# A change to a kernel

A Trainium2 kernel in raw Bass. Each change is traced through the code before it is run; then its result is given, and at the end why.

## The inputs

From the reference program:

~~~python
D_MODEL = 2048
BATCH = 1
SEQ = 512
DEPTH = 1
N_MEM = 256
MEM_HEADS = 4
MEM_HEAD_DIM = 128
MEM_WIDTH = MEM_HEADS * MEM_HEAD_DIM
MLA_HEADS = 8
QK_NOPE = 128
QK_ROPE = 64
V_HEAD = 128
Q_LORA = 512
KV_LORA = 512
ROPE_THETA = 10000.0
MAX_POS_OFFSET = 4096
Q_BLOCK = 128
MLA_WIDTH = MLA_HEADS * V_HEAD
LRU_WIDTH = 1024
LRU_BLOCKS = 8
LRU_BLOCK_DIM = LRU_WIDTH // LRU_BLOCKS
CONV_WIDTH = 4
CONV_PAD_LEFT = 2
LRU_C = 8.0
MIX_WIDTH = MLA_WIDTH + LRU_WIDTH
SPLIT_CQ = Q_LORA
SPLIT_CKV = SPLIT_CQ + KV_LORA
SPLIT_KPE = SPLIT_CKV + QK_ROPE
SPLIT_LRUX = SPLIT_KPE + LRU_WIDTH
IN_WIDTH = SPLIT_LRUX + LRU_WIDTH
PEER_HEADS = 8
N_KEYS = 128
N_EXPERTS = N_KEYS * N_KEYS
PEER_QUERY = 256
PEER_HALF = PEER_QUERY // 2
PEER_TOPK = 16
TOKEN_BLOCK = 128
DN_ALPHA = (2.0 * DEPTH) ** 0.25
DN_BETA = (8.0 * DEPTH) ** -0.25
LN_EPS = 1e-5
RMS_EPS = 1e-6
kernel_name = "hybrid_mla_rglru_peer_encoder"
~~~

The reference program's inputs, by name, type and shape:

~~~text
x: float32 [1, 512, 2048]
mem: float32 [1, 256, 2048]
positions: int32 [1, 512]
in_ln_g: float32 [2048]
in_ln_b: float32 [2048]
w_in: float32 [1, 2048, 3136]
q_norm_g: float32 [1, 512]
w_uq: float32 [1, 512, 1536]
kv_norm_g: float32 [1, 512]
w_ukv: float32 [1, 512, 2048]
conv_w: float32 [1, 4, 1024]
conv_b: float32 [1, 1024]
lru_wa: float32 [1, 2, 8, 128, 128]
lru_ba: float32 [1, 2, 1024]
lru_wx: float32 [1, 2, 8, 128, 128]
lru_bx: float32 [1, 2, 1024]
lru_lambda: float32 [1, 2, 1024]
attn_out_g: float32 [1, 1024]
lru_out_g: float32 [1, 1024]
w_out: float32 [1, 2048, 2048]
ln1_g: float32 [1, 2048]
ln1_b: float32 [1, 2048]
w_mq: float32 [1, 2048, 512]
w_mk: float32 [1, 2048, 512]
w_mv: float32 [1, 2048, 512]
w_mo: float32 [1, 512, 2048]
ln2_g: float32 [1, 2048]
ln2_b: float32 [1, 2048]
w_pq: float32 [1, 2048, 2048]
sub_keys1: float32 [1, 128, 128]
sub_keys2: float32 [1, 128, 128]
peer_u: float32 [1, 16384, 2048]
peer_v: float32 [1, 16384, 2048]
ln3_g: float32 [1, 2048]
ln3_b: float32 [1, 2048]
~~~

## The kernel

This version passes the check below. Parts that the changes do not touch are left out, as marked.

~~~python
import math
from contextlib import ExitStack
import numpy as np
import concourse.bass as bass
from concourse import mybir
F32 = mybir.dt.float32
I32 = mybir.dt.int32
U32 = mybir.dt.uint32
ALU = mybir.AluOpType
ACT = mybir.ActivationFunctionType
AX = mybir.AxisListType.X
P = 128
# ... lines 13 to 20 left out
ROPE = 64
# ... lines 22 to 25 left out
NK = 128
TOPK = 16
HK = PH * TOPK
# ... lines 29 to 56 left out
DB = 2
DT = DB * P
ET = 4
CH = 2 * TOPK
HC = 2
TG = 32
PW = 2 * TW
SLOTS = 4
TILES = [40, 32, 32, 24]
FIRST = [sum(TILES[:g]) for g in range(4)]
GCAP = max(TILES)
U_AHEAD = 4
PQ_AFTER = [2, 5, 8, 11]
TURN_AFTER = 17
ONEHOT_FROM = 19
RSTEPS = 2 * HK // 4
HALVES_BEFORE = 39
ROWS_BEFORE = HALVES_BEFORE // 2 + 1
POSITIONS = sum(TILES) - TILES[0] + sum(TILES)
def half_pos(k):
    n = k - HALVES_BEFORE
    return 1 + n if n < 4 else 5 + (n - 4) * (POSITIONS - 8) // (2 * RSTEPS - HALVES_BEFORE - 4)
ROUTE_POS = {8: 2, 15: 3}
W_UNITS = ([f"mix0.{h}.{c}" for h in range(2) for c in QUAD] + ["mix2.0a", "b0.q", "mix2.0", "mix2.1a"]
           + [f"b0.wo{c}" for c in QUAD] + ["mix2.1", "b0.pq0", "b0.pq1", "mix231.2", "mix231.3", "mix31.0", "mix31.1", "b0.pq2", "d.q", "b0.pq3a", "b0.pq3"] + [f"d.wo{c}" for c in QUAD]
           + ["b1.q", "d.pq0", "d.pq1a"] + [f"b1.wo{c}" for c in QUAD] + ["d.pq1", "d.pq2", "d.pq3"])
PART_UNITS = {"mix2.0a": 3, "mix2.0": 1, "mix2.1a": 1, "mix2.1": 3,
              "b0.pq3a": 1, "b0.pq3": 3, "d.pq1a": 1, "d.pq1": 3}
for _t in range(TILES[0]):
    W_UNITS.append(f"U0.{_t}")
    if _t in PQ_AFTER:
        W_UNITS.append(f"b1.pq{PQ_AFTER.index(_t)}")
W_UNITS += [f"U1.{_t}" for _t in range(U_AHEAD)]
for _g in range(4):
    W_UNITS += [f"V{_g}.{c}.{l}" for c in QUAD for l in range(TILES[_g] // ET)]
    if _g < 3:
# ... lines 93 to 104 stand in the diff
    if unit[:4] == "mix0":
        return 2
    return 1 if unit[0] in "UV" or ".wo" in unit else 4
W_AT, _n = {}, 0
for _u in W_UNITS:
    _n += pairs_of(_u)
    W_AT[_u] = _n
PE_STEPS = ([f"b0.x1T{q}" for q in QUAD] + ["b0.qT", "b0.sc", "b0.pT", "b0.pv"] + [f"b0.x2T{q}" for q in QUAD]
            + ["b0.pqT0", "b0.key0", "b0.pqT1", "b0.key1"] + [f"d.x1T{g}" for g in range(4)] + ["b0.pqT2"]
            + [f"d.x1T{g}" for g in range(4, 8)] + ["b0.key2", "d.sc0", "d.sc1", "d.pT0", "b0.pqT3", "d.pT1", "b0.key3",
                                                    "d.pv"]
            + [f"b1.x1T{q}" for q in QUAD] + [f"d.x2T{g}" for g in range(4)] + ["b1.qT", "b1.sc"]
            + [f"d.x2T{g}" for g in range(4, 8)]
            + ["b1.pT", "d.key0.0", "d.key0.1", "b1.pv", "d.key1.0", "d.key1.1", "d.key2.0", "d.key2.1"]
            + [f"b1.x2T{q}" for q in QUAD] + ["d.key3.0", "d.key3.1"]
            + [f"b1.{n}{c}" for c in QUAD for n in ("pqT", "key")])
PE_AT = {n: k + 1 for k, n in enumerate(PE_STEPS)}
ACT_STEPS = ([f"b0.x1T{q}" for q in QUAD] + ["b0.q", "b0.qT", "b0.exp", "b0.pT", "b0.pv"]
             + [f"b0.x2T{q}" for q in QUAD] + ["b0.pq0", "b0.pqT0", "b0.key0", "b0.pq1", "b0.pqT1", "b0.key1", "b0.pq2"]
             + [f"d.x1T{g}" for g in range(4)] + ["b0.pqT2"] + [f"d.x1T{g}" for g in range(4, 8)]
             + ["b0.key2", "d.q", "d.exp0", "d.exp1", "b0.pq3", "d.pT0", "b0.pqT3", "d.pT1", "b0.key3", "d.pv"]
             + [f"b1.x1T{q}" for q in QUAD] + ["b1.q"] + [f"d.x2T{g}" for g in range(4)] + ["b1.qT"]
             + [f"d.x2T{g}" for g in range(4, 8)] + ["b1.exp", "d.pq0", "b1.pT", "d.key0.0", "d.key0.1", "b1.pv"]
             + ["d.pq1", "d.key1.0", "d.key1.1", "d.pq2", "d.key2.0", "d.key2.1"] + [f"b1.x2T{q}" for q in QUAD]
             + ["d.pq3", "d.key3.0", "d.key3.1"] + [f"b1.{n}{c}" for c in QUAD for n in ("pq", "pqT", "key")])
ACT_AT = {n: k + 1 for k, n in enumerate(ACT_STEPS)}
DVE_STEPS = ([f"mix0.{c}" for c in QUAD] + ["ln1_0", "b0.max", "b0.prob", "mix2.0"]
             + [f"b0.wo{c}" for c in QUAD] + ["b0.x2", "mix2.1"]
             + [f"mix{b}.{c}" for c in (2, 3) for b in (2, 3, 1)] + ["ln1_2"]
             + [f"mix{b}.{c}" for c in (0, 1) for b in (3, 1)] + ["ln1_3", "ln1_1", "d.max0", "d.max1", "d.prob0", "d.prob1"]
# ... lines 135 to 142 stand in the diff
MORE_U, MORE_V = (26, 2 * HALVES_BEFORE - 22), (22, 2 * HALVES_BEFORE - 26)
def buffer_turns(times):
    last, turns = {}, []
    for r in range(4 * RSTEPS):
        open_now = [e for e in range(len(times)) if any(a <= r < b for a, b in times[e])]
        e = min(open_now, key=lambda k: last.get(k, -1))
        turns.append((e, last.get(e)))
        last[e] = r
    return turns
ALWAYS = (0, 4 * RSTEPS)
U_TURNS = buffer_turns([[ALWAYS], [ALWAYS], [MORE_U, (U2_FROM, 4 * RSTEPS)], [EARLY]])
V_TURNS = buffer_turns([[ALWAYS], [ALWAYS], [(V2_FROM, 4 * RSTEPS)], [MORE_V], [EARLY]])
U2_LATE = min(r for r in range(U2_FROM, 4 * RSTEPS) if U_TURNS[r][0] == 2)
U_MORE_LAST = max(r for r in range(U2_FROM) if U_TURNS[r][0] == 2)
V_MORE_LAST = max(r for r in range(V2_FROM) if V_TURNS[r][0] == 3)
def fills(turns, r):
    return sum(1 for k in range(r + 1) if turns[k][0] == turns[r][0])
def chunk_of(j):
    return j // 8 if j < RSTEPS // 2 else 12 + (j - RSTEPS // 2) // 8
class InOrder:
    def __init__(self, eng, sem):
        self.eng, self.sem, self.base, self.k, self.outer = eng, sem, 0, 0, []
    def __call__(self, ins, tick=None):
        ins.then_inc(self.sem, 1)
        self.k += 1
        self.eng.wait_ge(self.sem, self.base + self.k)
        if tick is not None:
            self.eng.sem_inc(tick, 1)
    def enter(self, i, per):
        self.outer.append((self.base + self.k, per))
        self.base, self.k = self.base + self.k + i * per, 0
# ... lines 174 to 177 left out
def build(nc, x, memT, pos, cols_d, w_once, w_mix, w_row, w_feat, wq_pairs, lru_w, keysT, gains, peer_u, peer_v,
          peer_ut, peer_vt, gates_d, out):
    N_ONCE = w_once.shape[0]
    with ExitStack() as ctx:
# ... lines 182 to 238 left out
        G = place("g", GCAP * DT, 32768)
# ... lines 240 to 244 left out
        assert at0[0] == SC2 and 32768 + GCAP * DT <= SC2
# ... lines 246 to 248 left out
        WS = place("gate staging", NK * TG, SC2)
# ... lines 250 to 255 left out
        TI = place("top index", 2 * CH, dt=U32)
        TIF = place("top index as float", 2 * CH)
# ... lines 258 to 270 left out
        IOTA = place("iota", NK)
# ... lines 272 to 276 left out
        TB = arena[:, at0[0]:at0[0] + 3 * DT]
        assert at0[0] + 3 * DT <= ARENA
        COLS = place("cols", NCOL)
        KEYS = place("keys", 2 * NK)
# ... lines 281 to 340 left out
        tb_mm, tb_ev = sem("tb_mm"), sem("tb_ev")
        hots_ready, oh_mm = sem("hots_ready"), sem("oh_mm")
        far_done, plain_ready = sem("far_done"), sem("plain_ready")
        ws_ev, gates_out = sem("ws_ev"), sem("gates_out")
        wd_in = [sem(f"wd_in{e}") for e in range(2)]
        wd_in_late = [sem(f"wd_in_late{e}") for e in range(2)]
# ... lines 347 to 352 left out
        def _(sp):
# ... lines 354 to 414 left out
            pairs(w_feat, 0, 4, "d.q")
            pairs(w_row, PQ + 12, 1, "b0.pq3a")
            pairs(w_row, PQ + 13, 3, "b0.pq3")
            for c in QUAD:
                pairs(w_row, MO + c, 1, f"d.wo{c}")
            pairs(w_row, MQ, 4, "b1.q")
            pairs(w_feat, 4, 4, "d.pq0")
            pairs(w_feat, 8, 1, "d.pq1a")
            for c in QUAD:
                pairs(w_row, MO + c, 1, f"b1.wo{c}")
            pairs(w_feat, 9, 3, "d.pq1")
            for c in (2, 3):
                pairs(w_feat, 4 + 4 * c, 4, f"d.pq{c}")
            def load_gates(q):
                if q >= 2:
                    sp.wait_ge(g_ready, q - 1)
                sp.dma_start(WD[q % 2].rearrange("p (g n) -> p g n", g=DT // TG),
                             gates_d[:, :, q * 8 * TG:(q + 1) * 8 * TG].rearrange("g p n -> p g n")
                             ).then_inc(wd_in[q % 2], 16)
            def store_gates(k):
                sp.wait_ge(ws_ev, 8 * k + 8)
                sp.dma_start(gates_d[k], WS).then_inc(gates_out, 16)
            def beside(p):
                for k in range(DT // TG):
                    if p == ONEHOT_FROM + 2 * k + SLOTS:
                        store_gates(k)
                        if k == DT // TG - 1:
                            sp.wait_ge(gates_out, 16 * (DT // TG))
                            load_gates(0)
                            load_gates(1)
                if p == TILES[0] + 3:
# ... lines 446 to 453 stand in the diff
                        sp.wait_ge(wb_used, W_AT[f"V2.3.{TILES[2] // ET - 1}"])
                        sp.dma_start(GAIN3_G, gains[6:7, :].partition_broadcast(P)).then_inc(gain3_in, 16)
                        sp.dma_start(GAIN3_B, gains[7:8, :].partition_broadcast(P)).then_inc(gain3_in, 16)
                    start += 2 * TILES[g]
            p = 0
            for g in range(4):
                for t in range(U_AHEAD if g == 1 else 0, TILES[g]):
                    pair(peer_ut[FIRST[g] + t], f"U{g}.{t}")
                    if g == 0 and t in PQ_AFTER:
                        c = PQ_AFTER.index(t)
                        pairs(w_row, PQ + 4 * c, 4, f"b1.pq{c}")
                    beside(p)
                    p += 1
                if g == 0:
                    for t in range(U_AHEAD):
                        pair(peer_ut[FIRST[1] + t], f"U1.{t}")
                        beside(p)
                        p += 1
                for c in QUAD:
                    for l in range(TILES[g] // ET):
                        pair(peer_vt[(FIRST[g] // ET + l) * 4 + c], f"V{g}.{c}.{l}")
                        beside(p)
                        p += 1
            sp.wait_ge(y_ready, 1)
            sp.dma_start(out[0:P, :], ACC).then_inc(y_out, 16)
            sp.wait_ge(y_ready, 2)
            sp.dma_start(out[P:2 * P, :], ACC1).then_inc(y_out, 16)
            for b in (2, 3):
                for half in range(2):
                    sp.wait_ge(y_ready, 2 * b + half - 1)
                    cols = slice(half * D // 2, (half + 1) * D // 2)
# ... lines 485 to 487 left out
        def _(pool):
# ... lines 489 to 492 left out
            pool.iota(IOTA, pattern=[[1, NK]], base=0, channel_multiplier=0,
# ... lines 494 to 514 left out
            def load_gates(q):
                pool.wait_ge(g_ready, q - 1)
                pool.dma_start(WD[q % 2].rearrange("p (g n) -> p g n", g=DT // TG),
                               gates_d[:, :, q * 8 * TG:(q + 1) * 8 * TG].rearrange("g p n -> p g n")
                               ).then_inc(wd_in_late[q % 2], 16)
            def u_row(r):
# ... lines 521 to 523 left out
                if r == U2_LATE:
                    pool.wait_ge(gates_out, 16 * (DT // TG))
                elif before is not None:
                    pool.wait_ge(u_free, before + 1)
                elif e == 2:
                    pool.wait_ge(steps_mm, PE_AT["d.pv"])
                elif e == 3:
                    pool.wait_ge(steps_dv, DVE_AT["b0.x2"])
                pool.indirect_dma_start(UB[e], None, peer_u, bass.IndirectOffsetOnAxis(ap=IDX[:, r:r + 1], axis=0)
                                        ).then_inc(u_full[e], 16)
            def v_row(r):
                e, before = V_TURNS[r]
                if before is not None:
                    pool.wait_ge(v_free, before + 1)
                elif e == 1:
                    pool.wait_ge(wb_used, W_AT["mix0.1.3"])
                elif e == 2:
                    pool.wait_ge(sk_free, 16)
                elif e == 3:
                    pool.wait_ge(steps_mm, PE_AT["d.pv"])
                elif e == 4:
                    pool.wait_ge(steps_dv, DVE_AT["b0.x2"])
                pool.indirect_dma_start(VB[e], None, peer_v, bass.IndirectOffsetOnAxis(ap=IDX[:, r:r + 1], axis=0)
                                        ).then_inc(v_full[e], 16)
            for s in range(4):
                u_row(s)
            for j in range(RSTEPS):
                for s in range(4):
                    if j + 1 < RSTEPS:
                        u_row(4 * j + 4 + s)
                    v_row(4 * j + s)
                    if 4 * j + s == EARLY[1] + 2:
                        pool.wait_ge(u_free, EARLY[1])
# ... lines 557 to 563 stand in the diff
        def _(pe):
            def tile_wait(t, ahead=0):
                pe.wait_ge(w_full[t % NW], ahead * (16 // NW) + 16 * (t // NW + 1))
            def tile(t):
                return W[:, (t % NW) * TW:(t % NW + 1) * TW]
            t = 0
            for h in range(MH):
                for half in range(2):
                    tile_wait(t)
                    if h == 0:
                        pe.wait_ge(mem_in[half], 16)
                    for k in range(8):
                        kt = half * 8 + k
                        last = pe.matmul(bank(h, MEM), tile(t)[:, k * P:(k + 1) * P], MEMT[:, kt * MEM:(kt + 1) * MEM],
                                         start=(kt == 0), stop=(kt == KT - 1))
                    last.then_inc(w_used, 1)
                    t += 1
            for j in range(8):
                tile_wait(t)
                for m in range(2):
                    for k in range(2):
                        kt = 2 * j + k
                        last = pe.matmul(bank(4 + m), MEMT[:, kt * MEM + m * P:kt * MEM + (m + 1) * P],
                                         tile(t)[:, k * 512:(k + 1) * 512], start=(kt == 0), stop=(kt == KT - 1))
                last.then_inc(w_used, 1)
                t += 1
            pe.wait_ge(consts2_set, 1)
            for b in range(NB):
                pe.wait_ge(ln0_done, b + 1)
                for q in range(4):
                    n = 4 * b + q
# ... lines 595 to 704 left out
            def turn(m):
# ... lines 706 to 722 left out
            for hp in range(PAIRS):
                for n in range(8):
# ... lines 725 to 730 left out
                    if m >= 2:
                        turn(m - 2)
                    if hp + 1 < PAIRS and n in (3, 4, 7):
                        query(hp + 1, (3, 4, 7).index(n))
# ... lines 735 to 822 left out
            def b_keys(b, c):
                evicted(f"b{b}.pqT{c}")
                for k in range(4):
                    last = pe.matmul(ps[:, 7, k * P:(k + 1) * P], QT[:, k * P:(k + 1) * P],
                                     KEYS[:, (k % 2) * NK:(k % 2 + 1) * NK], start=True, stop=True)
# ... lines 828 to 835 left out
            def d_features(k, unit, first=0, count=4):
                for f in range(first, first + count):
                    w = wpair()
                    for kt in range(KT):
                        last = pe.matmul(ps[:, k + f // 2, (f % 2) * DT:(f % 2 + 1) * DT], w[:, kt * P:(kt + 1) * P],
                                         XTD[:, kt * DT:(kt + 1) * DT], start=(kt == 0), stop=(kt == KT - 1))
                    used(last, unit)
            def d_scores():
                evicted("d.q")
                for tb in range(DB):
                    for h in range(MH):
                        last = pe.matmul(ps[:, 2 * tb + h // 2, (h % 2) * MEM:(h % 2 + 1) * MEM],
                                         QTD[:, h * DT + tb * P:h * DT + (tb + 1) * P], KM[:, h * MEM:(h + 1) * MEM],
# ... lines 849 to 856 left out
            def d_memory():
                evicted("d.pT1")
                for h in range(MH):
                    for m in range(2):
                        last = pe.matmul(ps[:, 4 + h // 2, (h % 2) * DT:(h % 2 + 1) * DT],
                                         VM[:, m * 512 + h * P:m * 512 + (h + 1) * P],
                                         DPRT[:, (2 * h + m) * DT:(2 * h + m + 1) * DT], start=(m == 0), stop=(m == 1))
                did(last, "d.pv")
                evicted("d.pv")
                for c in QUAD:
                    w = wpair()
                    for tb in range(DB):
                        if c >= 2:
                            told(f"d.wo{c - 2}.{tb}")
                        for kt in range(4):
                            last = pe.matmul(bank((c % 2) * 2 + tb), OTD[:, kt * DT + tb * P:kt * DT + (tb + 1) * P],
# ... lines 873 to 878 left out
            def d_keys(c):
                evicted(f"d.pq{c}")
                for tb in range(DB):
                    for f in range(4):
                        last = pe.matmul(ps[:, KEY_BANKS[c] + tb, f * P:(f + 1) * P],
                                         QF[c % 2][:, f * DT + tb * P:f * DT + (tb + 1) * P],
                                         KEYS[:, (f % 2) * NK:(f % 2 + 1) * NK], start=True, stop=True)
                    did(last, f"d.key{c}.{tb}")
            last_m = 8 * PAIRS - 1
            turn(last_m - 1)
            mix([0], [0], 0, 1, "mix0.0.0")
            turn(last_m)
# ... lines 891 to 950 left out
            b_scores(1)
            d_turned("x2T", "d.x2_1", 1)
            evicted("d.x2T7")
            d_pq(0)
            b_probs(1)
            d_keys(0)
            b_values(1, VALUE_BANK[1])
            d_features(2, "d.pq1a", 0, 1)
            evicted("d.key0.1")
            b_output(1)
            d_features(2, "d.pq1", 1, 3)
            told("b1.wo3")
            d_keys(1)
            d_pq(2)
            d_keys(2)
            evicted("d.key2.1")
            b_x2(1)
            d_pq(3)
            evicted("b1.x2T3")
            d_keys(3)
            def u_tile(g, t, between=None):
                e = FIRST[g] + t
                if e % 2 == 0 and e >= 8:
                    pe.wait_ge(gl_done, e // 2 - 3)
                w = wpair()
                for kt in range(KT):
                    if kt == KT // 2 and between is not None:
                        one_hots(between, 2)
                    last = pe.matmul(ps[:, (e // 2) % 4, (e % 2) * DT:(e % 2 + 1) * DT], w[:, kt * P:(kt + 1) * P],
                                     XTD[:, kt * DT:(kt + 1) * DT], start=(kt == 0), stop=(kt == KT - 1))
                used(last, f"U{g}.{t}")
# ... lines 982 to 988 stand in the diff
                        pe.wait_ge(ws_ev, n - 3)
                    for i in range(4):
                        last = pe.matmul(ps[:, 4 + n % 4, i * NK:(i + 1) * NK], OH[n % 2][:, (4 + i) * NK:(5 + i) * NK],
                                         OH[n % 2][:, i * NK:(i + 1) * NK], start=True, stop=True)
                    last.then_inc(oh_mm, 1)
            def v_quad(g, c, l):
                if c == 0 and l % 2 == 0:
                    pe.wait_ge(g_ready, FIRST[g] // 8 + l // 2 + 1)
                w = wpair()
                for tb in range(DB):
                    if l == 0 and g * 4 + c < 2:
                        pe.wait_ge(ws_ev, 8 * (DT // TG))
                    elif l == 0:
                        pe.wait_ge(x_added, 2 * (g * 4 + c - 2) + tb + 1)
                    for i in range(4):
                        t = 4 * l + i
                        last = pe.matmul(bank(4 + (c % 2) * 2 + tb), G[:, t * DT + tb * P:t * DT + (tb + 1) * P],
                                         w[:, i * 512:(i + 1) * 512], start=(t == 0), stop=(t == TILES[g] - 1))
                used(last, f"V{g}.{c}.{l}")
            def last_quads():
                n = TILES[3] // ET
                for l in range(n - SLOTS):
                    v_quad(3, 3, l)
                for tb in range(DB):
                    for l in range(n - SLOTS, n):
                        turn_of = at[0] + (l - (n - SLOTS) if tb == 0 else 0)
                        if tb == 0:
                            pe.wait_ge(wb_full[(turn_of + 1) % SLOTS], 16 * (turn_of // SLOTS + 1))
                        w = W2[(turn_of + 1) % SLOTS]
                        for i in range(4):
                            t = 4 * l + i
                            last = pe.matmul(bank(6 + tb), G[:, t * DT + tb * P:t * DT + (tb + 1) * P],
                                             w[:, i * 512:(i + 1) * 512], start=False, stop=(t == TILES[3] - 1))
# ... lines 1022 to 1025 left out
            for t in range(TILES[0]):
                if ONEHOT_FROM <= t < ONEHOT_FROM + DT // 16:
# ... lines 1028 to 1032 left out
                if t in PQ_AFTER:
                    b_pq(1, PQ_AFTER.index(t))
                if t - 1 in PQ_AFTER:
                    b_pq_turned(1, PQ_AFTER.index(t - 1))
                if t - 2 in PQ_AFTER:
                    b_keys(1, PQ_AFTER.index(t - 2))
# ... lines 1039 to 1048 left out
            for g in range(4):
                for c in QUAD:
# ... lines 1051 to 1053 left out
                    for l in range(TILES[g] // ET):
                        v_quad(g, c, l)
                if g < 3:
                    for t in range(0 if g else U_AHEAD, TILES[g + 1]):
# ... lines 1058 to 1060 left out
        def _(act):
# ... lines 1062 to 1219 left out
                product(f"b{b}.pqT{c}")
                did(evict(QT, bank(6)), f"b{b}.pqT{c}")
            def to_ring(n, k, name):
                product(name)
                if n >= 4:
                    act.wait_ge(sk_free, n - 3)
                did(evict(SK[n % 4], bank(k)), name)
            def keys(b, c):
                to_ring(c if b == 0 else 12 + c, 7, f"b{b}.key{c}")
            def d_turned(name, half):
                for g in range(4 * half, 4 * half + 4):
                    product(f"d.{name}{g}")
                    did(evict(XTD.rearrange("p (k t) -> p k t", k=KT)[:, 4 * (g % 4):4 * (g % 4) + 4, (g // 4) * P:(g // 4 + 1) * P],
                              bank(g % 4).rearrange("p (k t) -> p k t", k=4)), f"d.{name}{g}")
            def d_pq(c):
                product(f"d.pq{c}")
                did(evict(QF[c % 2], two_banks((c % 2) * 2)), f"d.pq{c}")
            def d_keys(c, tb):
                to_ring(4 + 2 * c + tb, KEY_BANKS[c] + tb, f"d.key{c}.{tb}")
            def gate_exps(n):
                c = (n - 4) // 2 if 4 <= n < 12 else n % 4
                act.wait_ge(top_done, n + 1)
                act.activation(GATE[:, c * CH:(c + 1) * CH], GATE[:, c * CH:(c + 1) * CH], ACT.Exp).then_inc(gate_exp, 1)
            steps = [0]
            def gelu_rows():
                j = steps[0]
                steps[0] += 1
                act.wait_ge(u_free, 4 * j + 4)
                if j >= 2:
                    act.wait_ge(act_done, j - 1)
                act.activation(GEL[j % 2], DOT[j % 2], ACT.Gelu).then_inc(gel_done, 1)
# ... lines 1251 to 1265 stand in the diff
                act.wait_ge(oh_mm, n + 1)
                i = n % 8
                if n == 0:
                    act.wait_ge(u_free, U_MORE_LAST + 1)
                    act.wait_ge(v_free, V_MORE_LAST + 1)
                elif i == 0:
                    act.wait_ge(gates_out, 2 * n)
                evict(WS.rearrange("p (a t) -> p a t", t=TG)[:, :, 4 * i:4 * i + 4],
                      bank(4 + n % 4).rearrange("p (t a) -> p a t", t=4)).then_inc(ws_ev, 1)
            def gelu_dense(g, t):
                act.wait_ge(wb_used, W_AT[f"U{g}.{t + 1}"])
                e = FIRST[g] + t
                act.activation(G[:, t * DT:(t + 2) * DT], bank((e // 2) % 4), ACT.Gelu).then_inc(gl_done, 1)
            def dense_probs_turned(tb):
                product(f"d.pT{tb}")
                did(evict(DPRT.rearrange("p (n t) -> p n t", n=8)[:, :, tb * P:(tb + 1) * P],
                          two_banks(2 * tb).rearrange("p (n t) -> p n t", n=8)), f"d.pT{tb}")
            queries(0)
            queries_turned(0)
            exps("b0.max", PR, 6, 0, "b0.exp")
            probs_turned(0)
            values_of(0)
            turned(0, "x2T")
            pq(0, 0)
            pq_turned(0, 0)
            keys(0, 0)
            act.activation(ACC, xrow(0), ACT.Copy, scale=ALPHA).then_inc(acc_ready, 1)
            pq(0, 1)
            pq_turned(0, 1)
            keys(0, 1)
            gate_exps(0)
            gelu_rows()
            gate_exps(1)
            gelu_rows()
            gelu_rows()
            gelu_rows()
            pq(0, 2)
            d_turned("x1T", 0)
            pq_turned(0, 2)
            d_turned("x1T", 1)
            keys(0, 2)
            product("d.q")
            did(evict(QTD, two_banks(6)), "d.q")
            gate_exps(2)
            gelu_rows()
            for tb in range(DB):
                exps(f"d.max{tb}", DPR[:, tb * 1024:(tb + 1) * 1024], 2 * tb, 1 + tb, f"d.exp{tb}")
            pq(0, 3)
            dense_probs_turned(0)
            pq_turned(0, 3)
            dense_probs_turned(1)
# ... lines 1317 to 1332 stand in the diff
            gelu_rows()
            gate_exps(4)
            d_pq(1)
            d_keys(1, 0)
            d_keys(1, 1)
            d_pq(2)
            d_keys(2, 0)
            d_keys(2, 1)
            turned(1, "x2T")
            gelu_rows()
            gate_exps(5)
            d_pq(3)
            d_keys(3, 0)
            gelu_rows()
            gate_exps(6)
            d_keys(3, 1)
            gelu_dense(0, 0)
            gelu_rows()
            gate_exps(7)
            pq(1, 0)
            gelu_dense(0, 2)
            pq_turned(1, 0)
            keys(1, 0)
            gelu_dense(0, 4)
            gelu_rows()
            gate_exps(8)
            pq(1, 1)
            pq_turned(1, 1)
            gelu_dense(0, 6)
            keys(1, 1)
            gelu_rows()
            gate_exps(9)
            pq(1, 2)
            gelu_dense(0, 8)
            pq_turned(1, 2)
            keys(1, 2)
            gelu_dense(0, 10)
            gelu_rows()
            gate_exps(10)
            pq(1, 3)
            pq_turned(1, 3)
            gelu_dense(0, 12)
            keys(1, 3)
            gate_exps(11)
            gelu_dense(0, 14)
# ... lines 1378 to 1389 stand in the diff
                    t += 2
                if n in GELU_AT:
                    gelu_rows()
                stage_gates(n)
            for t in range(t, TILES[0], 2):
                gelu_dense(0, t)
                if t == TILES[0] - 6:
                    gate_exps(12)
            gate_exps(13)
            assert steps[0] == ROWS_BEFORE, steps
            def rows_until(p):
                while steps[0] < RSTEPS and half_pos(2 * steps[0] - 1) <= p:
                    gelu_rows()
                if p in ROUTE_POS:
                    gate_exps(12 + ROUTE_POS[p])
            for p in range(U_AHEAD):
                rows_until(p)
            p = U_AHEAD
            for g in range(4):
                for _ in range(TILES[g]):
                    rows_until(p)
                    p += 1
                if g == 0:
                    act.wait_ge(wb_used, W_AT[f"V0.3.{TILES[0] // ET - 1}"])
                    for t in range(0, U_AHEAD, 2):
                        gelu_dense(1, t)
                if g < 3:
                    for t in range(0 if g else U_AHEAD, TILES[g + 1]):
                        if t % 2:
                            gelu_dense(g + 1, t - 1)
                        rows_until(p)
# ... lines 1421 to 1424 left out
        def _(dve):
# ... lines 1426 to 1565 left out
            def rotated(e):
                here = slice(e * ROPE, (e + 1) * ROPE)
                dve.tensor_tensor(QZ[e][here, :], QC[here, :], TMP[here, :], ALU.add).then_inc(qr_done, 1)
# ... lines 1569 to 1622 left out
            def probs(pr, u, exped, name):
# ... lines 1624 to 1626 left out
                did(dve.tensor_tensor(pr, pr, RINV[u].unsqueeze(2).broadcast_to([P, MH, MEM]), ALU.mult), name)
# ... lines 1628 to 1646 left out
            def best_keys(n, keys_there):
                dve.wait_ge(steps_ev, ACT_AT[keys_there])
                tick()
                top16(SK[n % 4], NK, TV, TI, 2 * HC)
                dve.sem_inc(sk_free, 1)
                link(dve.tensor_tensor(four(CAND), tv[:, :, 0, :].unsqueeze(3).broadcast_to(shape),
                                       tv[:, :, 1, :].unsqueeze(2).broadcast_to(shape), ALU.add), dve_tick)
            def best_pairs(b, c):
# ... lines 1655 to 1657 left out
                dve.tensor_tensor(GATE[:, c * CH:(c + 1) * CH].rearrange("p (h k) -> p h k", k=TOPK), cv,
                                  cv[:, :, 0:1].broadcast_to([P, HC, TOPK]), ALU.subtract).then_inc(top_done, 1)
# ... lines 1660 to 1665 left out
                iota = IOTA[:, 0:TOPK].unsqueeze(1).unsqueeze(1).broadcast_to(shape)
                here = slice((b % 2) * HK + c * CH, (b % 2) * HK + (c + 1) * CH)
                numbers = (S1, S2) if b < 2 else (S1D[:, here], S2D[:, here])
                for half, place_f in ((0, CAF), (1, CBF)):
                    link(dve.tensor_tensor(four(EQ), place_f.rearrange("p (h k) -> p h k", k=TOPK).unsqueeze(3)
                                           .broadcast_to(shape), iota, ALU.is_equal))
                    link(dve.tensor_tensor(four(EQ), four(EQ), tif[:, :, half, :].unsqueeze(2).broadcast_to(shape),
                                           ALU.mult))
                    link(dve.tensor_reduce(numbers[half], EQ.rearrange("p (n a) -> p n a", a=TOPK), AX, ALU.add))
                if b < 2:
                    dve.scalar_tensor_tensor(out=IDX[:, here], in0=S1, scalar=float(NK), in1=S2, op0=ALU.mult,
                                             op1=ALU.add).then_inc(idx_ready, 1)
            def gates(n, b, c):
# ... lines 1679 to 1682 left out
                dve.tensor_tensor(GATE4[:, b * HK + c * CH:b * HK + (c + 1) * CH].rearrange("p (h k) -> p h k", k=TOPK),
                                  gate, GR.unsqueeze(2).broadcast_to([P, HC, TOPK]), ALU.mult).then_inc(gated, 1)
# ... lines 1685 to 1691 left out
                e = V_TURNS[r][0]
                acc = ACC if r < HK else ACC1
                dve.wait_ge(v_full[e], 16 * fills(V_TURNS, r))
                if r % HK == 0:
                    dve.wait_ge(acc_ready, r // HK + 1)
                else:
                    dve.wait_ge(v_free, r)
                dve.scalar_tensor_tensor(out=acc, in0=VB[e], scalar=AV[r // 4 % 2][:, r % 4:r % 4 + 1], in1=acc,
                                         op0=ALU.mult, op1=ALU.add).then_inc(v_free, 1)
            rows = [0]
            def row_ahead(k):
                j, part = divmod(k, 4)
                if part == 0:
                    dve.wait_ge(gel_done, j + 1)
                    if j % 8 == 0:
                        dve.wait_ge(gated, chunk_of(j) + 1)
                    dve.tensor_tensor(AV[j % 2], GEL[j % 2], GATE4[:, 4 * j:4 * j + 4], ALU.mult).then_inc(act_done, 1)
                if j + 1 < RSTEPS:
                    dot(k + 4)
            def row_add(k):
                if k % 4 == 0:
                    dve.wait_ge(act_done, k // 4 + 1)
                add_row(k)
            def row(k):
                row_ahead(k)
                row_add(k)
            def some_rows(n):
                for k in range(rows[0], rows[0] + n):
                    row(k)
                rows[0] += n
            def one_hot_vectors(n):
# ... lines 1723 to 1739 stand in the diff
            def add_dense(g, c, blocks=range(DB)):
                if g == 3 and c == 3 and blocks[0] == 0:
                    dve.wait_ge(first_sum, 1)
                else:
                    dve.wait_ge(wb_used, W_AT[f"V{g}.{c}.{TILES[g] // ET - 1}"])
                for tb in blocks:
                    xs = X[:, (2 + tb) * D + c * 512:(2 + tb) * D + (c + 1) * 512]
                    add = bank(4 + (c % 2) * 2 + tb)
                    if g == 0:
                        last = dve.scalar_tensor_tensor(out=xs, in0=xs, scalar=ALPHA, in1=add, op0=ALU.mult, op1=ALU.add)
                    else:
                        last = dve.tensor_tensor(xs, xs, add, ALU.add)
                    last.then_inc(x_added, 1)
            def d_route(n, between):
                b, c = 2 + n % 2, n // 2 - 2
                best_keys(n, f"d.key{c}.{n % 2}")
                some_rows(between)
                best_pairs(b, c)
            def d_gates(n):
                gates(n, 2 + n % 2, n // 2 - 2)
            dve.wait_ge(gain1_in, 32)
            dve.wait_ge(gain2_in, 32)
            for c in QUAD:
                add_mix(0, c, c, f"mix0.1.{c}")
            first_norm(0, "mix0.3")
            biggest(6, 0, "b0.sc", "b0.max")
            probs(PR, 0, "b0.exp", "b0.prob")
            add_mix(2, 0, 0, "mix2.0")
            for c in QUAD:
                add_memory(0, c, 4 + c, f"b0.wo{c}", f"b0.wo{c}")
            layer_norm(0, "b0.wo3", GAIN_G, GAIN_B, "b0.x2")
# ... lines 1771 to 1773 left out
            best_keys(1, "b0.key1")
            dot(0)
            dot(1)
            best_pairs(0, 1)
            dot(2)
            dot(3)
            gates(0, 0, 0)
            some_rows(2)
            gates(1, 0, 1)
            some_rows(2)
            for k, b in enumerate((2, 3, 1)):
                add_mix(b, 2, k, "mix231.2")
            some_rows(4)
            for k, b in enumerate((2, 3, 1)):
                add_mix(b, 3, 3 + k, "mix231.3")
            first_norm(2, "mix2.3")
            some_rows(2)
            for k, b in enumerate((3, 1)):
                add_mix(b, 0, 6 + k, "mix31.0")
            some_rows(4)
            for k, b in enumerate((3, 1)):
                add_mix(b, 1, k, "mix31.1")
            first_norm(3, "mix3.1")
            first_norm(1, "mix1.1")
            best_keys(2, "b0.key2")
            best_pairs(0, 2)
            some_rows(2)
            for tb in range(DB):
                biggest(2 * tb, 1 + tb, f"d.sc{tb}", f"d.max{tb}")
            gates(2, 0, 2)
            for tb in range(DB):
# ... lines 1805 to 1811 stand in the diff
                if c == 0:
                    best_pairs(0, 3)
# ... lines 1814 to 1819 stand in the diff
            some_rows(6)
            d_route(4, 2)
            for c in QUAD:
                add_memory(1, c, 4 + c, f"b1.wo{c}", f"b1.wo{c}")
            layer_norm(1, "b1.wo3", GAIN_G, GAIN_B, "b1.x2")
            some_rows(2)
            d_gates(4)
            d_route(5, 2)
            d_gates(5)
            some_rows(2)
            for n in range(6, 12):
                d_route(n, 2)
                if n < 10:
                    some_rows(2)
                d_gates(n)
            some_rows(2)
            dve.wait_ge(tb_ev, 1)
            for n in range(DT // 4):
                one_hot_vectors(n)
                if n in HOT_ROWS:
                    some_rows(1)
            best_keys(12, "b1.key0")
            best_pairs(1, 0)
            some_rows(2)
            gates(12, 1, 0)
            best_keys(13, "b1.key1")
            best_pairs(1, 1)
            assert rows[0] == 2 * HALVES_BEFORE, rows
            def rows_until(p):
                while rows[0] < 4 * RSTEPS and half_pos(rows[0] // 2) <= p:
                    some_rows(2)
# ... lines 1851 to 1863 left out
            for p in range(U_AHEAD):
                for q in range(TILES[0] // 8):
                    if weigh_pos(q) == p:
# ... lines 1867 to 1869 left out
            for g in range(4):
                first = FIRST[g] // 8
                for c in QUAD:
# ... lines 1873 to 1876 left out
                    for l in range(TILES[g] // ET):
                        if c == 0:
                            for i in range(TILES[g] // 8):
                                if weigh_pos(first + i) == p:
# ... lines 1881 to 1892 left out
                if g < 3:
                    for t in range(0 if g else U_AHEAD, TILES[g + 1]):
                        for i in range(TILES[g + 1] // 8):
                            if weigh_pos(FIRST[g + 1] // 8 + i) == p:
# ... lines 1897 to 1899 left out
            for tb in range(DB):
# ... lines 1901 to 1909 left out
                for half in range(2):
                    cols = slice(half * D // 2, (half + 1) * D // 2)
# ... lines 1912 to 1914 left out
def kernel(**a):
# ... lines 1916 to 1978 left out
    gates_d = nc.dram_tensor("dense_gates", (DT // TG, P, NK * TG), F32, kind="Internal").ap()
# ... lines 1980 to 1982 left out
~~~

## The check

Each version is built for the chip and then run in the instruction-level simulator with its race detector on. The run must end, and the outputs must be finite and agree with the reference within bounds. A version can fail by a data race, a semaphore race, a deadlock, NaN or inf, wrong values, a read of memory that it has not written, or a refusal by the build. The simulator fills memory that was never written with NaN and refuses most reads of bytes that still belong to an earlier tile. The race detector takes semaphore waits and drains, with what follows from them, as order. Queue order serves between TensorE's matmuls and transposes, except in the row-tile case below; on another engine it does not order a compute instruction's write after an earlier compute instruction's read, whatever the distance. It also counts as data races, when nothing orders them, two engines on one PSUM bank and 32-partition quadrant, reads included; two matmuls from different row tiles of one tiling mode into one bank and quadrant; and two Pool instructions in which different Q7 cores both read or both write the same 16 partitions, the cores being counted from each operand's start partition. A wait on an engine's compute instruction covers its earlier compute instructions. Most reads of SBUF or PSUM bytes last written under another tensor's name are refused, padding included.

## Change 1, to the kernel above

~~~diff
--- before.py
+++ after.py
@@ -93,12 +93,13 @@
         W_UNITS += [f"U{_g + 1}.{t}" for t in range(0 if _g else U_AHEAD, TILES[_g + 1])]
 def weigh_pos(q):
     if q < TILES[0] // 8:
-        return (0, 0, 4, 5, 8)[q]
+        return (0, 0, 3, 3, 5)[q]
     g = max(k for k in range(4) if FIRST[k] // 8 <= q)
     i = q - FIRST[g] // 8
     start = sum(TILES[:g]) + sum(TILES[1:g])
-    return start + 12 + 8 * i if 8 * i + 8 < TILES[g] else start + TILES[g]
+    return start + 12 + 8 * i if 8 * i + 8 < TILES[g] else start + TILES[g] - (1 if g == 3 else 0)
 GATES_AFTER = {q: 2 * sum(1 for k in range(2 * RSTEPS) if half_pos(k) < weigh_pos(q - 2)) + 5 for q in range(5, NK // 8)}
+GATES_AFTER[4] = 2 * HALVES_BEFORE + 2 * (weigh_pos(2) - 1) + 1
 def pairs_of(unit):
     if unit in PART_UNITS:
         return PART_UNITS[unit]
@@ -135,8 +136,9 @@
              + [f"d.wo{c}.{tb}" for c in QUAD for tb in range(DB)] + ["d.x2_0", "d.x2_1", "b1.max", "b1.prob"]
              + [f"b1.wo{c}" for c in QUAD] + ["b1.x2"])
 DVE_AT = {n: k + 1 for k, n in enumerate(DVE_STEPS)}
-HOT_ROWS = [3 * i + 2 for i in range(20)]
+HOT_ROWS = [2, 5, 8, 11, 14, 17, 19, 21, 24, 27, 31, 35, 38, 41, 43, 45, 48, 51, 55, 59]
 GELU_AT = [HOT_ROWS[4 * k + 3] + 2 for k in range(5)]
+PLAIN_BY_ACT = [n for n in range(DT // 4) if n % 8 not in (2, 3, 4)]
 U2_FROM = 2 * HALVES_BEFORE + 6
 V2_FROM = 2 * HALVES_BEFORE + 30
 EARLY = (0, 16)
@@ -446,8 +448,6 @@
                     load_gates(2)
                 if p == TILES[0] + 4:
                     load_gates(3)
-                if p == TILES[0] + 8:
-                    load_gates(4)
                 start = 0
                 for g in range(4):
                     if p == start + 2 * TILES[g] + SLOTS and g == 2:
@@ -557,7 +557,7 @@
                         pool.wait_ge(v_free, EARLY[1])
                         pool.dma_start(GAIN_G, gains[4:5, :].partition_broadcast(P)).then_inc(gain2_in, 16)
                         pool.dma_start(GAIN_B, gains[5:6, :].partition_broadcast(P)).then_inc(gain2_in, 16)
-                    for q in range(5, NK // 8):
+                    for q in range(4, NK // 8):
                         if GATES_AFTER[q] == 4 * j + s:
                             load_gates(q)
         @block.tensor
@@ -982,7 +982,8 @@
             def one_hots(first, count):
                 for n in range(first, first + count):
                     pe.wait_ge(hots_ready, n + 1)
-                    pe.wait_ge(plain_ready, n + 1)
+                    if n in PLAIN_BY_ACT:
+                        pe.wait_ge(plain_ready, PLAIN_BY_ACT.index(n) + 1)
                     if n < 4:
                         pe.wait_ge(tb_ev, 1)
                     else:
@@ -1251,15 +1252,16 @@
                 if j == RSTEPS // 2:
                     act.activation(ACC1, xrow(1), ACT.Copy, scale=ALPHA).then_inc(acc_ready, 1)
             def plain_vectors(n):
+                made = PLAIN_BY_ACT.index(n)
                 if n >= 2:
                     act.wait_ge(oh_mm, n - 1)
-                if n:
-                    act.wait_ge(plain_ready, n)
+                if made:
+                    act.wait_ge(plain_ready, made)
                 for i in range(4):
                     t = DT + 4 * n + i
                     last = act.activation(FAR[:, i * NK:(i + 1) * NK], IOTA, ACT.Abs, scale=-1.0, bias=TB[:, t:t + 1])
                 last.then_inc(far_done, 1)
-                act.wait_ge(far_done, n + 1)
+                act.wait_ge(far_done, made + 1)
                 act.activation(OH[n % 2][:, 4 * NK:8 * NK], FAR, ACT.Relu, scale=-1.0, bias=ONES[:, 0:1]
                                ).then_inc(plain_ready, 1)
             def stage_gates(n):
@@ -1317,16 +1319,16 @@
             keys(0, 3)
             product("d.pv")
             did(evict(OTD, two_banks(4)), "d.pv")
-            gelu_rows()
             gate_exps(3)
             queries(1)
             d_turned("x2T", 0)
             queries_turned(1)
             d_turned("x2T", 1)
+            gelu_rows()
             exps("b1.max", PR, 6, 0, "b1.exp")
-            gelu_rows()
             d_pq(0)
             probs_turned(1)
+            gelu_rows()
             d_keys(0, 0)
             d_keys(0, 1)
             values_of(1)
@@ -1378,12 +1380,12 @@
             act.wait_ge(tb_mm, 1)
             turn = two_banks(4)
             evict(TB, turn[:, 0:3 * DT]).then_inc(tb_ev, 1)
+            act.wait_ge(tb_ev, 1)
+            plain_vectors(0)
             gelu_rows()
             t = ONEHOT_FROM // 2 * 2 - 2
-            act.wait_ge(tb_ev, 1)
-            plain_vectors(0)
             for n in range(DT // 4):
-                if n + 1 < DT // 4:
+                if n + 1 in PLAIN_BY_ACT:
                     plain_vectors(n + 1)
                 if n % 8 == 1:
                     gelu_dense(0, t)
@@ -1723,17 +1725,21 @@
                 if n >= 2:
                     dve.wait_ge(oh_mm, n - 1)
                 oh = OH[n % 2].rearrange("p (a t n) -> p a t n", a=2, t=4)
+                here = slice(4 * n, 4 * n + 4)
                 turn = TB.rearrange("p (a t) -> p a t", a=3)
+                if n not in PLAIN_BY_ACT:
+                    dve.tensor_tensor(oh[:, 1], IOTA.unsqueeze(1).broadcast_to([P, 4, NK]),
+                                      turn[:, 1, here].unsqueeze(2).broadcast_to([P, 4, NK]), ALU.is_equal)
                 for i in range(4):
                     last = dve.tensor_scalar(oh[:, 0, i], IOTA, turn[:, 0, 4 * n + i:4 * n + i + 1],
                                              turn[:, 2, 4 * n + i:4 * n + i + 1], ALU.is_equal, ALU.mult)
                 last.then_inc(hots_ready, 1)
             def weigh(q, i):
                 dve.wait_ge(gl_done, 4 * q + 4)
-                if q < 5:
+                if q < 4:
                     dve.wait_ge(wd_in[q % 2], 16 * (q // 2 + 1))
                 else:
-                    dve.wait_ge(wd_in_late[q % 2], 16 * ((q - 5) // 2 + 1))
+                    dve.wait_ge(wd_in_late[q % 2], 16 * (q // 2 - 1))
                 g = G[:, i * 8 * DT:(i + 1) * 8 * DT].rearrange("p (e g t) -> p e g t", e=8, t=TG)
                 dve.tensor_tensor(g, g, WD[q % 2].rearrange("p (g e t) -> p e g t", e=8, t=TG), ALU.mult
                                   ).then_inc(g_ready, 1)
@@ -1805,7 +1811,6 @@
                 probs(DPR[:, tb * 1024:(tb + 1) * 1024], 1 + tb, f"d.exp{tb}", f"d.prob{tb}")
             some_rows(2)
             best_keys(3, "b0.key3")
-            some_rows(2)
             for c in QUAD:
                 for tb in range(DB):
                     add_memory(2 + tb, c, (c % 2) * 2 + tb, f"d.wo{c}", f"d.wo{c}.{tb}")
@@ -1814,6 +1819,7 @@
             dve.wait_ge(gain2_in, 64)
             layer_norm(2, "d.wo3.0", GAIN_G, GAIN_B, "d.x2_0")
             layer_norm(3, "d.wo3.1", GAIN_G, GAIN_B, "d.x2_1")
+            some_rows(2)
             gates(3, 0, 3)
             biggest(6, 0, "b1.sc", "b1.max")
             probs(PR, 0, "b1.exp", "b1.prob")
~~~

### Trace

1. The hunks, in the diff's order.
- `weigh_pos`: group 0 becomes (0,0,3,3,5), and the last octet of group 3 comes one position earlier. `GATES_AFTER[4]` is added. This touches WD, G and `g_ready`.
- `HOT_ROWS` is a new list, so `GELU_AT` changes, and `PLAIN_BY_ACT` is new.
- SP drops `load_gates(4)` and Pool takes it, on `wd_in_late`.
- PE: `plain_ready` is counted only for ACT-made vectors.
- ACT: `plain_vectors` is renumbered with `made`, which touches FAR, OH, `far_done` and `plain_ready`.
- ACT: two `gelu_rows()` move around the b1 steps, and one moves after `plain_vectors(0)`.
- DVE: a `tensor_tensor` writes the upper half of OH for n%8 in 2,3,4.
- DVE: `weigh` gets new thresholds, and `some_rows(2)` moves behind the two layer norms.

2. Constants. HK=128, RSTEPS=64, POSITIONS=216. FIRST=[0,40,72,104], so octets start at 0,5,9,13. `half_pos(39..43)`=1,2,3,4,5. `GATES_AFTER[4]`=78+4+1=83. For q=5, 41 halves lie below 3, giving 87. For q=6, 43 halves lie below 5, giving 91. The three loads stay in order.

3. Can Pool's blocking load 4 starve DVE? It waits `g_ready` 3, which is weigh 2 at p=3. Rows 78..81 run at p=1,2 and need dots through 85. When Pool reaches the load it has issued `u_row(87)` and `v_row(83)`. `v_row(83)` has two buffers, so it needs row 81, done at p=2. U buffer 2 opens at 84, so `u_row(87)` needs dot 84, made in `row_ahead(80)` at p=2. Even if `rows_until(3)` ran first, rows 82,83 need only dots through 87. No cycle forms.

4. Is WD[0] protected? Weigh 2 waited `wd_in[0]` 32, and its completion is `g_ready` 3, so load 4 overwrites a slot that has been read. The DRAM source is stored already: `u_row(84)`=`U2_LATE` waited `gates_out` 128 earlier on Pool. DVE thresholds `16*(q//2-1)` give 16 for q=4,5, 32 for q=6,7, and 96 for q=14,15. Slot 0 carries q=4,6,..,14 (six loads) and slot 1 carries q=5,..,15 (six). Load 6 waits `g_ready` 5, so two loads never share a semaphore in flight, the hazard the Trainium skill's DMA page describes. The counts agree.

5. Weigh 2 and 3 at p=3 need SP's loads 2 and 3, at SP positions 43 and 44. The pair at 44 needs the slot of position 40, which is U1.0. PE runs U1.0 before V0 and needs only `gl_done` 17, from ACT's group 0 work. Loads 2 and 3 wait `g_ready` 1 and 2, both from p=0. Weigh 4 at p=5 falls in the c==0 loop (p=4..13) and needs `gl_done` 20 and load 4. Every octet is met.

6. Position 191. Group 3 has start 104+64=168, so U3 covers 168..191 and V3 follows. The weigh is found in the U loop at t=23. It needs `gl_done` 64; ACT at t=23 runs `gelu_dense(3,22)` before `rows_until`, and that waits only for U3.23. ACT's row work through 190 ends with half 119, which is at 5+76*208//85=190; half 120 is at 193. No row work lies at 191, so the order of weigh and rows there does not matter. Load 15: 115 halves lie below 180, giving 235. `v_row(235)` needs row 232 and `u_row(239)` needs dot 236, both in half 116 at 183. It is issued in time.

7. OH, n=2. DVE waits `oh_mm` 1, so matmul 0 has read OH[0], and that matmul had waited for ACT's write. n=4 follows matmul 2. At n=5 ACT waits `oh_mm` 4, covering DVE's n=3 write and its read. PE waits `hots_ready` n+1, incremented by the last `tensor_scalar`, and a wait on it covers the earlier `tensor_tensor`. Neither write is unordered.

8. Operands: `oh[:,1]` is [P,4,128], IOTA broadcasts to it, and `turn[:,1,here]` is [P,4] broadcast over 128. These are SBUF fp32 operands from partition 0. TB is written by ACT and DVE waited `tb_ev`. Columns DT+4n+i are the ones ACT used. For whole numbers, `is_equal` equals relu(1-|t-iota|), and the first plane is compared the same way.

9. ACT numbering: `PLAIN_BY_ACT`=0,1,5,6,7,8,9,13,...,63, 40 entries. For n=5, made=2: it waits `plain_ready` 2 before rewriting FAR, then `far_done` 3. For n=63, made=39 and `far_done` is 40. PE waits index+1. FAR stays ordered.

10. Rows in the one-hot phase. DVE's rows before it sum to 56, plus 20 hot, plus 2 gives 78, as asserted. `GELU_AT`=[13,23,37,47,61] gives j=15..19. j=15 needs row 59 (n=11), and row 60 at n=14 needs j=15. j=16: row 63 at 21, row 64 at 24. j=17: 35, then 38. j=18: 45, then 48. j=19: row 75 at 59, row 76 after the loop. At n=47 ACT's `plain_vectors(48)` needs matmul 46, which DVE fed before n=48. j=14 needs row 55, done before the phase; row 56 waits for it at n=2, and ACT issues it directly after `plain_vectors(0)`. ACT now gates fewer matmuls before each `gelu_dense`, so those waits are no tighter. No cycle forms.

11. Moved `some_rows(2)`. 18 rows are done before the `gain2_in` 64 wait instead of 20. Can Pool still issue the gain loads after `v_row(18)`? U buffers 0,1 serve 16..25: `u_row(22)` follows 20 and needs dot 20, made in row 16. `v_row(18)` follows 16 and needs row 16. Both exist, and the `u_free`/`v_free` 16 waits hold too.

12. ACT's j=5 needs row 19, now after `layer_norm(3)`. ACT reaches it after `d_turned("x2T", 1)`, whose source is that norm. `gates(3)` needs `gate_exps(3)`, issued earlier on ACT. Row 20 comes after `b1.prob`, and ACT issues j=5 before `b1.exp`. Row 24 needs j=6, which needs row 23 and follows `probs_turned(1)`, fed by `b1.prob`. DVE is then inside `some_rows(6)`, so it resolves. j=7 needs 28 rows, reached in `d_route(4,2)`, whose keys precede it on ACT.

13. Bodies of `dot`, the layer norm and some loops are left out. `layer_norm(1)` followed by `some_rows(2)`, and rows followed by gates, occur elsewhere with the same helpers, and these helpers carry their own waits where printed. No printed line breaks them.

14. The riskiest new access is DVE's write of the upper OH half. It is closed by `dve.wait_ge(oh_mm, n - 1)` and by PE's `hots_ready` wait. The tightest wait is the gain load with 18 rows done, and it closes at row 16. No fault was found, and the forecast is a pass, with the unprinted helpers as the residual doubt.

Verdict before the run: it passes the check (chance of passing: 85 in 100).

### Result

The version passed the check.

## Why change 1 passed

A near version deadlocked:

~~~text
DeadlockException: Deadlock detected!
simulate(): machine quiescent with 5 timeline(s) still parked — deadlock:
  Core 0: DVE waits for ACT, ACT waits for DVE.
  The program has branches, so an instruction said to be still to come may never run.
  Core 0: DVE is stuck at I-15250 (EventSemaphore, just before kernel.py:1744): gl_done (Sem203) is 63 and must be >= 64. ACT I-10713 (Activation, kernel.py:1280) would add 1, but comes 2 instructions after I-10710, where ACT is stuck.
[cut]
~~~

From that version to this one:

~~~diff
--- before.py
+++ after.py
@@ -94,9 +94,9 @@
 def weigh_pos(q):
     if q < TILES[0] // 8:
-        return (0, 0, 3, 5, 8)[q]
+        return (0, 0, 3, 3, 5)[q]
     g = max(k for k in range(4) if FIRST[k] // 8 <= q)
     i = q - FIRST[g] // 8
     start = sum(TILES[:g]) + sum(TILES[1:g])
-    return start + 12 + 8 * i if 8 * i + 8 < TILES[g] else start + TILES[g] - (3 if g == 3 else 0)
+    return start + 12 + 8 * i if 8 * i + 8 < TILES[g] else start + TILES[g] - (1 if g == 3 else 0)
 GATES_AFTER = {q: 2 * sum(1 for k in range(2 * RSTEPS) if half_pos(k) < weigh_pos(q - 2)) + 5 for q in range(5, NK // 8)}
 GATES_AFTER[4] = 2 * HALVES_BEFORE + 2 * (weigh_pos(2) - 1) + 1
@@ -1327,7 +1327,7 @@
             gelu_rows()
             exps("b1.max", PR, 6, 0, "b1.exp")
-            gelu_rows()
             d_pq(0)
             probs_turned(1)
+            gelu_rows()
             d_keys(0, 0)
             d_keys(0, 1)
~~~

The place most likely to break is the last weigh, octet 15. It waits `gl_done` 64, which comes from `gelu_dense(3, 22)`. ACT issues that at t=23, position 168+23=191, after all row work due through position 190.

That row work includes `gelu_rows()` for j=60, because `half_pos(119)` = 5+76*208//85 = 190. It waits `u_free` 244, whose last dot DVE makes in `row_ahead(239)`, in half 119, also at position 190. The rule is in the code: DVE may not wait for that GELU before it has done half 119.

The line `start + TILES[g] - (1 if g == 3 else 0)` gives 168+24-1=191, so half 119 is already done. No row work falls at 191, since half 120 is at 193, so the order inside that position is harmless.

The near version subtracted 3 and weighed at 189. DVE waited for `gl_done` 64 with half 119 still ahead. The message shows exactly that wait: `gl_done` is 63, and the missing increment lies behind an ACT instruction that waits for DVE. The message does not name what ACT waits on; it is likely the `u_free` 244 wait of j=60. The other differing values touch octets 3 and 4 and an early `gelu_rows()`, and none of them delays the 64th increment.

On a chip. No chip run of this version is shown, and a pass in the simulator leaves that open.

The trace in hindsight. The forecast was right. Step 6 decided it: it placed the last weigh at 191, `gelu_dense(3,22)` at t=23, half 119 at 190 and half 120 at 193, and all four recount correctly. 

Step 13 rests on left-out bodies of `dot`, the norms and some loops. The pass settles that doubt for this run in the simulator. It also settles the doubts about load 4 on Pool, the renumbered `plain_ready` counts and the gain load after 18 rows.

To carry over. When a wait for another engine's counter is moved earlier in a position schedule, find where that engine issues the last increment. Then check that everything it waits for before that point lies ahead of the moved wait on the waiting engine.
